# A change to a kernel

A Trainium2 kernel in raw Bass. Each change is traced through the code before it is run; then its result is given, and at the end why.

## The inputs

From the reference program:

~~~python
D_MODEL = 1024
BATCH = 1
SEQ = 512
DEPTH = 2
DEC_BATCH = 8
DEC_SEQ = 1
PAST_LEN = 4096
PAGE_SIZE = 128
RET_HEADS = 4
RET_DK = 256
RET_DV = 512
RET_QK = RET_HEADS * RET_DK
RET_V = RET_HEADS * RET_DV
RET_CHUNK = 128
ROPE_THETA = 10000.0
LRU_WIDTH = 1280
LRU_BLOCKS = 16
LRU_BLOCK = LRU_WIDTH // LRU_BLOCKS
LRU_C = 8.0
CONV_W = 4
D_FF = -(-8 * D_MODEL // (3 * 256)) * 256
EPS = 1e-6
IN_SIZES = (RET_QK, RET_QK, RET_V, RET_V, LRU_WIDTH, LRU_WIDTH, D_MODEL, D_MODEL)
IN_TOTAL = sum(IN_SIZES)
IN_SPLITS = tuple(int(s) for s in np.cumsum(IN_SIZES)[:-1])
kernel_name = "retention_rglru_gated_hybrid_step"
_drawn_inputs = setup_inputs
def setup_inputs(seed: int = 0) -> dict:
    key = jax.random.key(seed)
    ks = jax.random.split(key, 24)
    f32 = jnp.float32
    def nrm(k, shape, s):
        return jax.random.normal(k, shape, f32) * s
    u = jax.random.uniform(ks[15], (DEPTH, LRU_WIDTH), f32, minval=0.9, maxval=0.999)
    a0 = u ** (1.0 / LRU_C)
    lam = jnp.log(a0) - jnp.log1p(-a0)
    return {
        "x_prompt": nrm(ks[0], (BATCH, SEQ, D_MODEL), 1.0),
        "x_sample": nrm(ks[1], (DEC_BATCH, DEC_SEQ, D_MODEL), 1.0),
        "state_ret": nrm(ks[2], (DEPTH, DEC_BATCH, RET_HEADS, RET_DK, RET_DV), 0.5),
        "state_lru": nrm(ks[3], (DEPTH, DEC_BATCH, LRU_WIDTH), 0.5),
        "state_conv": nrm(ks[4], (DEPTH, DEC_BATCH, CONV_W - 1, LRU_WIDTH), 1.0),
        "w_in": nrm(ks[5], (DEPTH, D_MODEL, IN_TOTAL), D_MODEL ** -0.5),
        "norm_mix": 1.0 + nrm(ks[6], (DEPTH, D_MODEL), 0.02),
        "gn_gain": 1.0 + nrm(ks[7], (DEPTH, RET_V), 0.02),
        "w_ret_out": nrm(ks[8], (DEPTH, RET_V, D_MODEL), RET_V ** -0.5),
        "conv_w": nrm(ks[9], (DEPTH, CONV_W, LRU_WIDTH), CONV_W ** -0.5),
        "conv_b": nrm(ks[10], (DEPTH, LRU_WIDTH), 0.02),
        "lru_wa": nrm(ks[11], (DEPTH, LRU_BLOCKS, LRU_BLOCK, LRU_BLOCK), LRU_BLOCK ** -0.5),
        "lru_ba": nrm(ks[12], (DEPTH, LRU_WIDTH), 0.02),
        "lru_wx": nrm(ks[13], (DEPTH, LRU_BLOCKS, LRU_BLOCK, LRU_BLOCK), LRU_BLOCK ** -0.5),
        "lru_bx": nrm(ks[14], (DEPTH, LRU_WIDTH), 0.02),
        "lru_lambda": lam,
        "w_lru_out": nrm(ks[16], (DEPTH, LRU_WIDTH, D_MODEL), LRU_WIDTH ** -0.5),
        "b_gate": nrm(ks[17], (DEPTH, 2, D_MODEL), 0.02),
        "w_o": nrm(ks[18], (DEPTH, D_MODEL, D_MODEL), D_MODEL ** -0.5),
        "norm_ffn": 1.0 + nrm(ks[19], (DEPTH, D_MODEL), 0.02),
        "w_gate_up": nrm(ks[20], (DEPTH, D_MODEL, 2 * D_FF), D_MODEL ** -0.5),
        "w_down": nrm(ks[21], (DEPTH, D_FF, D_MODEL), D_FF ** -0.5),
        "norm_final": 1.0 + nrm(ks[22], (D_MODEL,), 0.02),
    }
def setup_inputs(seed=0):
    import zlib
    import numpy as np
    out = dict(_drawn_inputs(seed))
    spreads = {}
    factors = {'gn_gain': 5.757,
     'lru_ba': 8.0,
     'lru_bx': 7.574,
     'b_gate': 8.0,
     'norm_ffn': 2.772,
     'norm_final': 2.784}
    for name, (base, spread) in spreads.items():
        noise = np.random.default_rng([zlib.crc32(name.encode()), seed]).standard_normal(out[name].shape)
        drawn = base * np.exp(spread * noise) if base else spread * noise
        out[name] = __import__('jax').numpy.asarray(drawn.astype(out[name].dtype))
    for name, factor in factors.items():
        out[name] = (out[name] * factor).astype(out[name].dtype)
    return out
~~~

## The kernel

This version passes the check below. Parts that the changes do not touch are left out, as marked.

~~~python
from contextlib import ExitStack
import concourse.bass as bass
from concourse import mybir
F32 = mybir.dt.float32
F32R = mybir.dt.float32r
ACT = mybir.ActivationFunctionType
ALU = mybir.AluOpType
AX = mybir.AxisListType
P = 128
DEPTH, DM, SEQ, NS = 2, 1024, 512, 8
TOK = SEQ + NS
HALF = TOK // 2
MT = DM // P
HEADS, DK, DV = 4, 256, 512
KT, VT = DK // P, DV // P
TT = SEQ // P
LW, CW, NBLK = 1280, 4, 16
LT = LW // P
GROUPS = 2
GT = LT // GROUPS
DFF = 2816
FH = 2
FT = DFF // P // FH
EPS = 1e-6
UW = 8 * P
BLK = LW // NBLK
BAND = [sorted({(b * BLK + e) // P for b in range(t * P // BLK, (t * P + P - 1) // BLK + 1)
                for e in (0, BLK - 1)}) for t in range(GT)]
QK, GATES = 2 * KT, VT
YG_UNIT = [(MT + 2 * len(BAND[t])) // 2 for t in range(GT)]
MG_UNIT = (2 * MT + GT) // 3
LRU_GATES = [n for t in range(GT) for n in (YG_UNIT[t],) * 2]
assert MG_UNIT * 3 == 2 * MT + GT
K_DOWN = (6, FT - 6)
U_HEAD = QK + VT + GATES + MT // 2
RUNS = ([(HEADS * U_HEAD, (MT,))]
        + [(1, (MT,) * GT + tuple(LRU_GATES) + (MT,) * GT), (MT, (GT,)), (1, tuple(LRU_GATES)),
           (MT, (MG_UNIT,) * 3), (MT, (MT,))] + [(2 * FT, (MT,)), (MT, K_DOWN)] * FH)
B_LRU = HEADS * U_HEAD
X_EARLY = 2
B_X = [[B_LRU + t - (MT // 2 if t < X_EARLY else 0) for t in range(GT)],
       [B_LRU + 3 * GT + t for t in range(GT)]]
B_Y = [B_LRU + GT, B_LRU + 4 * GT + MT]
B_OUT = B_LRU + 4 * GT
B_MERGE = B_LRU + 6 * GT + MT
B_WO = B_MERGE + 3 * MT
B_FFN = B_WO + MT
U_FFN = 2 * FT + 2 * MT
UNITS = B_FFN + FH * U_FFN
assert UNITS == sum(n * len(w) for n, w in RUNS)
T_HEAD = QK + VT + GATES + 2 + MT
C_LRU = HEADS * T_HEAD
C_X = [[C_LRU + t - (MT if t < X_EARLY else 0) for t in range(GT)],
       [C_LRU + 4 * GT + t for t in range(GT)]]
C_Y = [C_LRU + GT, C_LRU + 5 * GT + MT]
C_OUT = C_LRU + 5 * GT
C_MERGE = C_LRU + 8 * GT + MT
C_WO = C_MERGE + 3 * MT
C_FFN = C_WO + MT
T_FFN = 2 * FT + MT
TILES = C_FFN + FH * T_FFN
TILE0 = 2
TG = [0, 1, 4, 2]
T_MEAN, T_VAR = 3, 5
UG = [0, 1, 3, 2]
assert UNITS % 2 == TILES % 2 == U_HEAD % 2 == T_HEAD % 2 == C_MERGE % 2 == B_MERGE % 2 == MT // 2 % 2 == 0
N_SC, N_TK, N_VS, N_TV, N_AT, N_ST = 0, 4, 6, 7, 11, 15
AUX_USES = 17
BANK = [0, 1, 2, 3, 0, 1, 2, 3, 0, 1, 2, 0, 1, 2, 0, 1, 2]
BANK_SO = 3
PREV = [max([m for m in range(n) if BANK[m] == BANK[n]], default=None) for n in range(AUX_USES)]
ST_OFF = [sum(SEQ - P * i for i in range(j)) for j in range(TT + 1)]
SRING, VRING = 4, 2
SUSES = [len(range(r, NS, SRING)) for r in range(SRING)]
PC_GN, PC_CW, PC_CB, PC_BA, PC_BX, PC_BG, PC_SP = 0, 16, 56, 66, 76, 86, 102
PCOLS = 112
def build(nc, wstream, xt, params, norms, tables, dec, kdt, slru, sconv, sret, ident,
          yt, ret_p, ret_s, lru_o, conv_p, conv_s, vscr):
    ctx = ExitStack()
    with ctx:
        def sb(name, shape, dt=F32):
            return ctx.enter_context(nc.sbuf_tensor(name, shape, dt))
        def sem(name):
            return ctx.enter_context(nc.semaphore(name))
        X = sb("residual", [P, MT, TOK])
        XH = sb("x_high", [P, MT, TOK], F32R)
        XL = sb("x_low", [P, MT, TOK], F32R)
        WR = sb("w_raw", [P, 2, UW])
        WH = sb("w_high", [P, 2, UW], F32R)
        WL = sb("w_low", [P, 2, UW], F32R)
        ACC = sb("ret_acc", [P, MT, TOK])
        COS = sb("cos_r", [P, TOK])
        SIN = sb("sin_r", [P, TOK])
        DEC = sb("decay", [P, SEQ])
        RINV = sb("rinv", [P, TOK])
        ONES = sb("ones", [P, P])
        ID = sb("ident_sb", [P, P])
        PAR = sb("params_all", [P, DEPTH, PCOLS])
        CUR = sb("params_cur", [P, PCOLS])
        NRM = sb("norms_all", [P, 2 * DEPTH + 1, MT])
        GAIN = sb("gain_cur", [P, MT])
        GAIN2 = GAIN[:, :].rearrange("p (n two) -> p two n", two=2)
        KDT = sb("kd_all", [P, HEADS, TT + 1])
        KDC = sb("kd_cur", [P, TT + 1])
        GNC = sb("gn_cur", [P, VT])
        SLR = sb("state_lru_sb", [P, LT, NS])
        SCV = sb("state_conv_sb", [P, LT, CW - 1, NS])
        LRO = sb("lru_out_sb", [P, LT, NS + 1])
        CVP = sb("conv_p_sb", [P, LT, CW - 1])
        CVS = sb("conv_s_sb", [P, LT, CW - 1, NS])
        EPST2 = sb("eps", [P, 2])
        EPST, TOUCH = EPST2[:, 0:1], EPST2[:, 1:2]
        KSC = sb("k_sample", [P, KT, NS])
        R_HEAD = 4 * KT * TOK + 2 * TT * DV + 2 * TT * DK + 2 * ST_OFF[TT]
        R = sb("split_scratch", [P, max(R_HEAD, 2 * FT * TOK, (2 * MT - 1) * TOK + 2 * GT * TOK)], F32R)
        def rview(off, a, b):
            return R[:, off:off + a * b].rearrange("p (a b) -> p a b", a=a)
        QH, QL, KH, KL = (rview(i * KT * TOK, KT, TOK) for i in range(4))
        o = 4 * KT * TOK
        VH, VL = rview(o, TT, DV), rview(o + TT * DV, TT, DV)
        OGH, OGL = rview(o, VT, TOK), rview(o + VT * TOK, VT, TOK)
        o += 2 * VT * TOK
        KDH, KDL = rview(o, TT, DK), rview(o + TT * DK, TT, DK)
        o += 2 * TT * DK
        STH, STL = R[:, o:o + ST_OFF[TT]], R[:, o + ST_OFF[TT]:o + 2 * ST_OFF[TT]]
        XCH, XCL = (rview(i * GT * TOK, GT, TOK) for i in range(2))
        GLH, GLL = (rview((2 * MT - 1 + i * GT) * TOK, GT, TOK) for i in range(2))
        MH, ML = rview(0, MT, TOK), rview(MT * TOK, MT, TOK)
        AH, AL = rview(0, FT, TOK), rview(FT * TOK, FT, TOK)
        sizes = [("qk", 2 * KT * TOK), ("vo", VT * TOK), ("sg", VT * TOK), ("rt", 2 * TOK),
                 ("s", 3 * KT * DV), ("t", KT * DV), ("vb", VRING * DV), ("s3", KT * DV), ("sum", TOK)]
        FA = sb("scratch", [P, sum(n for _, n in sizes)])
# ... lines 133 to 136 left out
        def fview(off, a, b):
            return FA[:, off:off + a * b].rearrange("p (a b) -> p a b", a=a)
        QF, KF = fview(at["qk"], KT, TOK), fview(at["qk"] + KT * TOK, KT, TOK)
        SQ4 = fview(at["t"], VT, TOK)
        VF = OF = fview(at["vo"], VT, TOK)
        SG = fview(at["sg"], VT, TOK)
        STF = FA[:, at["sg"]:at["sg"] + ST_OFF[TT]]
        RT = fview(at["rt"], 2, TOK)
        SF = fview(at["rt"], KT, DV)
        SS = [fview(at["s"] + r * KT * DV, KT, DV) for r in range(3)] + [fview(at["s3"], KT, DV)]
        TS = [fview(at["t"], KT, DV), fview(at["rt"], KT, DV)]
        VB = fview(at["vb"], VRING, DV)
        VS = FA[0:NS, at["t"]:at["t"] + DV]
        SUM = RSTD = FA[:, at["sum"]:at["sum"] + TOK]
        SSQ = FA[:, at["s3"]:at["s3"] + TOK]
        SQT = fview(at["rt"], 2, TOK)
        e_, z_, z2, acc = (DEC[:, LT * i:LT * (i + 1)] for i in range(4))
        ACCL = fview(0, MT, TOK)
        o = MT * TOK
        XCF = fview(o, GT, TOK)
        o += GT * TOK
        LA, IX, YF, AF = (fview(o + 2 * i * TOK, 2, TOK) for i in range(4))
        o += 8 * TOK
        DF, HF, XR = (FA[:, o + i * TOK:o + (i + 1) * TOK] for i in range(3))
        assert o + 3 * TOK <= pos
        ZM = fview(MT * TOK, 4, TOK)
        MG = FA[:, (MT + 4) * TOK:(MT + 5) * TOK]
        BG = CUR[:, PC_BG:PC_BG + 2 * MT].rearrange("p (w n two) -> p w two n", w=2, two=2)
        FG = fview(0, 2, TOK)
        FF = FA[:, 2 * TOK:3 * TOK]
        PP = ctx.enter_context(nc.psum_tensor("proj", [P, 2, 2, 512], F32))
        AUX = ctx.enter_context(nc.psum_tensor("aux", [P, 4, 512], F32))
        names = ("go_pool go_pe setup_ld boot w_split w_used p_done t_free "
                 "rope_done qk_high qk_low st_high st_low aux_mm aux_free kv_high kv_low "
                 "vs_st dec_ld trig_ld silu_g t_mul s_new so_done gn_sum centred gn_sq gn_sd og_full og_high "
                 "og_low sfin_st sq_mm state_ld xc_full xc_high xc_low gate_r gate_i th_full d_full "
                 "w_sqrt y_gelu gl_full gl_high gl_low small_rd small_st sg_m mg_full mg_high mg_low "
                 "x_full x_sq x_high_s x_low_s x_sd f_silu f_full f_high f_low ones_ok y_full y_st").split()
        s = {n: sem(n) for n in names}
        w_ld = [sem(f"w_loaded{j}") for j in range(2)]
        s_ld = [sem(f"s_loaded{j}") for j in range(SRING)]
        s_st = [sem(f"s_stored{j}") for j in range(SRING)]
        x_ld = [sem(f"x_loaded{m}") for m in range(MT)]
        v_ld = [sem(f"vb_loaded{j}") for j in range(VRING)]
        def halves(ap):
            return ap.rearrange("p (t b) -> p t b", t=2)
        def pair_row(t, i, j):
            return t[:, :, :].rearrange("p (n two) t -> p two n t", two=2)[:, j, bass.ds(i, 1), :].rearrange(
                "p a t -> p (a t)")
        def slot(idx):
            return (TILE0 + idx) % 2
        def pp(idx):
            return PP[:, slot(idx), :, 0:HALF]
        def runs():
            base = 0
            for times, blocks in RUNS:
                if len(blocks) % 2 and times > 1:
                    times, blocks = times // 2, blocks * 2
                yield base, times, blocks
                base += times * len(blocks)
# ... lines 197 to 224 left out
                            pool.sem_inc(s["go_pool"], 1)
                            pool.tensor_scalar(WH[:, j, w], WR[:, j, w], 1.0, 0.0, ALU.mult, ALU.add)
                            pool.drain()
                            pool.tensor_tensor(WL[:, j, w], WR[:, j, w], WH[:, j, w].bitcast(F32),
                                               ALU.subtract).then_inc(s["w_split"], 1)
        @block.tensor
        def _(pe):
            def product(outs, w, blk, xs, first, last):
                started = blk
                for n, (wt, xi) in enumerate(((WH, 0), (WH, 1), (WL, 0))):
                    for out, x in zip(outs, xs):
                        m = pe.matmul(out, wt[:, w, blk * P:(blk + 1) * P], x[xi],
                                      start=first and n == 0, stop=last and n == 2)
                        if not started:
                            m.then_inc(s["w_used"], 1)
                            started = True
                return m
            def tile_begin(tb, idx):
                pe.wait_ge(s["t_free"], tb + (idx - 1))
            def unit_begin(ub, u):
                pe.wait_ge(s["w_split"], ub + (u + 3))
            def pairs(hi, lo, k):
                return [(hi[:, k, c * HALF:(c + 1) * HALF], lo[:, k, c * HALF:(c + 1) * HALF])
                        for c in range(2)]
            def whole(ub, u, tb, idx, hi, lo, made=None, count=0, midway=None):
                unit_begin(ub, u)
                tile_begin(tb, idx)
                outs = [PP[:, slot(idx), c, 0:HALF] for c in range(2)]
                for k in range(MT):
                    if made is not None:
                        pe.wait_ge(made, count + (k + 1))
                    if midway and k == MT // 2:
                        midway()
                    m = product(outs, u % 2, k, pairs(hi, lo, k), k == 0, k == MT - 1)
                m.then_inc(s["p_done"], 1)
            def spread(ub, u, size, tb, idx, hi, lo, ks, q):
                tile_begin(tb, idx)
                outs = [PP[:, slot(idx), c, 0:HALF] for c in range(2)]
                for k in ks:
                    if q % size == 0:
                        unit_begin(ub, u + q // size)
                    m = product(outs, (u + q // size) % 2, q % size, pairs(hi, lo, k),
                                k == ks[0], k == ks[-1])
                    q += 1
                m.then_inc(s["p_done"], 1)
                return q
            def column_sums(tb, idx, src):
                tile_begin(tb, idx)
                for c in range(2):
                    m = pe.matmul(PP[:, slot(idx), c, 0:HALF], ONES[:], src[:, c * HALF:(c + 1) * HALF],
                                  start=True, stop=True)
                m.then_inc(s["p_done"], 1)
            def norm_sums():
                for c in range(2):
                    m = pe.matmul(AUX[:, c, 0:HALF], ONES[:], SSQ[:, c * HALF:(c + 1) * HALF],
                                  start=True, stop=True)
                m.then_inc(s["sq_mm"], 1)
            pe.sem_inc(s["p_done"], TILE0)
            pe.sem_inc(s["w_used"], 2)
            pe.wait_ge(s["ones_ok"], 1)
            pe.wait_ge(s["setup_ld"], 16 * 4)
            with pe.Fori(0, DEPTH) as layer:
                ub0, tb0 = layer * UNITS, layer * TILES + TILE0
                def ret_out(hh, ub, u0, tb, i0):
                    for m_ in range(MT):
                        if m_ % 2 == 0:
                            unit_begin(ub, u0 + m_ // 2)
                        tile_begin(tb, i0 + m_)
                        outs = [PP[:, slot(i0 + m_), c, 0:HALF] for c in range(2)]
                        for k in range(VT):
                            if m_ == 0:
                                pe.wait_ge(s["og_low"], hh * VT + (k + 1 - VT))
                            m = product(outs, (u0 + m_ // 2) % 2, (m_ % 2) * VT + k, pairs(OGH, OGL, k),
                                        k == 0, k == VT - 1)
                        m.then_inc(s["p_done"], 1)
                def x_tile(g, t):
                    whole(ub0, B_X[g][t], tb0, C_X[g][t], XH, XL)
                def one_head(head, first):
                    hh = layer * HEADS + head
                    if first:
                        ub, tb, uv, v0 = ub0, tb0, QK, QK
                    else:
                        ub, tb = ub0 - MT // 2 + head * U_HEAD, tb0 - MT + head * T_HEAD
                        uv, v0 = QK + MT // 2, QK + MT
                    for i in range(QK):
                        if first and i == 0:
                            whole(ub, i, tb, i, XH, XL, s["x_low_s"], layer * (2 * MT))
                            norm_sums()
                        else:
                            whole(ub, i, tb, i, XH, XL)
                    if not first:
                        ret_out(hh, ub, QK, tb, QK)
                    for i in range(VT):
                        whole(ub, uv + i, tb, v0 + i, XH, XL)
                    pe.wait_ge(s["qk_low"], hh * 2 + 2)
                    def aux_begin(n):
                        if PREV[n] is not None:
                            pe.wait_ge(s["aux_free"], hh * AUX_USES + (PREV[n] + 1))
                    for j in range(TT):
                        aux_begin(N_SC + j)
                        for d in range(KT):
                            for n, (a, b) in enumerate(((KH, QH), (KH, QL), (KL, QH))):
                                m = pe.matmul(AUX[:, BANK[N_SC + j], 0:SEQ - j * P],
                                              a[:, d, j * P:(j + 1) * P], b[:, d, j * P:SEQ],
                                              start=d == n == 0, stop=d == KT - 1 and n == 2)
                        m.then_inc(s["aux_mm"], 1)
                    for i in range(TT // 2):
                        aux_begin(N_TK + i)
                        for j in range(2):
                            for d in range(KT):
                                m = pe.transpose(
                                    AUX[:, BANK[N_TK + i], (j * KT + d) * P:(j * KT + d + 1) * P],
                                    KF[:, d, (2 * i + j) * P:(2 * i + j + 1) * P], ID[:])
                        m.then_inc(s["aux_mm"], 1)
                    pe.wait_ge(s["t_free"], tb + (v0 + VT))
                    aux_begin(N_VS)
                    for e in range(VT):
# ... lines 342 to 344 left out
                    def v_by_token(j):
                        aux_begin(N_TV + j)
                        for e in range(VT):
                            m = pe.transpose(AUX[:, BANK[N_TV + j], e * P:(e + 1) * P],
                                             VF[:, e, j * P:(j + 1) * P], ID[:])
                        m.then_inc(s["aux_mm"], 1)
                    def gate(e, midway=None):
                        whole(ub, uv + VT + UG[e], tb, v0 + VT + TG[e], XH, XL, midway=midway)
                    def attend(e):
                        aux_begin(N_AT + e)
                        for j in range(TT):
                            for n, (a, b) in enumerate(((VH, STH), (VH, STL), (VL, STH))):
                                m = pe.matmul(AUX[:, BANK[N_AT + e], j * P:SEQ],
                                              a[:, j, e * P:(e + 1) * P],
                                              b[:, ST_OFF[j]:ST_OFF[j + 1]],
                                              start=j == n == 0, stop=j == TT - 1 and n == 2)
                        m.then_inc(s["aux_mm"], 1)
                    def final_state(d):
                        aux_begin(N_ST + d)
                        for j in range(TT):
                            for n, (a, b) in enumerate(((KDH, VH), (KDH, VL), (KDL, VH))):
                                m = pe.matmul(AUX[:, BANK[N_ST + d], :], a[:, j, d * P:(d + 1) * P],
                                              b[:, j, :], start=j == n == 0,
                                              stop=j == TT - 1 and n == 2)
                        m.then_inc(s["aux_mm"], 1)
                    def sample_out(b):
                        pe.wait_ge(s["s_new"], hh * NS + (b + 1))
                        for e in range(VT):
                            for d in range(KT):
                                m = pe.matmul(AUX[:, BANK_SO, e * NS + b:e * NS + b + 1],
                                              SS[b % SRING][:, d, e * P:(e + 1) * P],
                                              QF[:, d, SEQ + b:SEQ + b + 1],
                                              start=b == e == d == 0, stop=d == KT - 1,
                                              skip_group_check=True)
                        m.then_inc(s["so_done"], 1)
                    v_by_token(0)
                    gate(0)
# ... lines 382 to 394 left out
                    final_state(1)
                    pe.wait_ge(s["gn_sum"], hh * 2 + 1)
                    column_sums(tb, v0 + VT + T_MEAN, SUM)
                    gate(2)
                    pe.wait_ge(s["gn_sum"], hh * 2 + 2)
                    column_sums(tb, v0 + VT + T_VAR, SUM)
                one_head(0, True)
# ... lines 402 to 406 left out
                def y_gates(g):
                    for t in range(GT):
                        u, idx = B_Y[g] + 2 * t, C_Y[g] + 3 * t
                        q = spread(ub0, u, YG_UNIT[t], tb0, idx, XH, XL, range(MT), 0)
                        pe.wait_ge(s["xc_low"], layer * LT + (g * GT + BAND[t][-1] + 1))
                        for w in range(2):
                            q = spread(ub0, u, YG_UNIT[t], tb0, idx + 1 + w, XCH, XCL, BAND[t], q)
                def lru_out(u, units, idx, tiles):
                    pe.wait_ge(s["w_split"], ub0 + (u + 3) + units)
                    pe.wait_ge(s["t_free"], tb0 + (idx - 1) + tiles)
                    outs = [PP[:, slot(idx), c, 0:HALF] for c in range(2)]
                    for k in range(GT):
                        m = product(outs, u % 2, k, pairs(GLH, GLL, k), k == 0, k == GT - 1)
                    m.then_inc(s["p_done"], 1)
# ... lines 421 to 444 left out
                for f in range(FH):
# ... lines 446 to 453 left out
                    def down(i, j, meet=False):
                        idx = bt + 2 * FT + j
                        pe.wait_ge(s["t_free"], tb0 + (idx - 1) + 2 * i)
                        outs = [PP[:, slot(idx), c, 0:HALF] for c in range(2)]
                        k = 0
                        for v in range(2):
                            u = bu + 2 * FT + 2 * j + v
                            pe.wait_ge(s["w_split"], ub0 + (u + 3) + 4 * i)
                            for b in range(K_DOWN[v]):
                                if meet:
# ... lines 464 to 475 left out
        def _(dve):
            tt, ts, stt = dve.tensor_tensor, dve.tensor_scalar, dve.scalar_tensor_tensor
            def done(tb, idx):
                dve.wait_ge(s["p_done"], tb + (idx + 1))
            def norm_low(x, xh, xl, gain, j, first):
                if first:
                    ts(SSQ, SQT[:, j, :], 1.0, None, ALU.mult)
                else:
                    tt(SSQ, SSQ, SQT[:, j, :], ALU.add)
                return stt(xl, x, gain, xh.bitcast(F32), ALU.mult, ALU.subtract)
            def root_inverse(dst):
                return dve.reciprocal(dst, dst)
            dve.sem_inc(s["t_free"], TILE0)
            dve.memset(EPST, EPS).then_inc(s["boot"], 1)
            dve.memset(ACC[:], 0.0)
            dve.wait_ge(s["setup_ld"], 16 * 4)
            dve.tensor_copy(GAIN[:], NRM[:, 0, :])
            dve.drain().then_inc(s["boot"], 1)
            for m in range(MT):
                dve.wait_ge(s["x_high_s"], m + 1)
                norm_low(X[:, m, :], XH[:, m, :], XL[:, m, :], GAIN[:, m:m + 1], m % 2, m == 0
                         ).then_inc(s["x_low_s"], 1)
                dve.drain()
            with dve.Fori(0, DEPTH) as layer:
                tb0 = layer * TILES + TILE0
                nb = layer * (2 * MT)
                dve.drain()
                dve.tensor_copy(CUR[:], PAR[:, bass.ds(layer, 1), :].rearrange("p a n -> p (a n)"))
                dve.wait_ge(s["x_sd"], layer * 2 + 1)
                root_inverse(RINV[:])
                dve.drain()
                dve.wait_ge(s["trig_ld"], layer * 32 + 32)
                tt(COS[:], COS[:], RINV[:], ALU.mult)
                tt(SIN[:], SIN[:], RINV[:], ALU.mult)
                def ret_tail(hh):
                    dve.wait_ge(s["gn_sd"], hh)
                    root_inverse(RSTD).then_inc(s["t_free"], 1)
                    dve.drain()
                    for e in range(VT):
                        tt(SG[:, e, :], SG[:, e, :], RSTD, ALU.mult).then_inc(s["og_full"], 1)
                    dve.drain()
                def og_split(hh):
                    for e in range(VT):
                        dve.wait_ge(s["og_high"], hh * VT + (e + 1 - VT))
                        stt(OGL[:, e, :], SG[:, e, :], GNC[:, e:e + 1], OGH[:, e, :].bitcast(F32),
                            ALU.mult, ALU.subtract).then_inc(s["og_low"], 1)
                def ret_add(tb, i0, m_):
                    done(tb, i0 + m_)
                    tt(halves(ACC[:, m_, :]), pp(i0 + m_), halves(ACC[:, m_, :]), ALU.add
                       ).then_inc(s["t_free"], 1)
                def one_head(head, first):
                    hh = layer * HEADS + head
                    tb, v0 = (tb0, QK) if first else (tb0 - MT + head * T_HEAD, QK + MT)
                    g0 = v0 + VT
                    dve.drain()
                    dve.tensor_copy(KDC[:], KDT[:, bass.ds(head, 1), :].rearrange("p a n -> p (a n)"))
                    if not first:
                        ret_tail(hh)
                    dve.wait_ge(s["sfin_st"], hh * 16 + 16)
                    def low(dst, src, hi, scale, n):
                        dve.wait_ge(s["qk_high"], hh * 2 + n)
                        stt(dst, src, scale, hi.bitcast(F32), ALU.mult, ALU.subtract
                            ).then_inc(s["qk_low"], 1)
                    def rotate(n, dst, meanwhile):
                        done(tb, n)
                        tt(halves(dst[:, 0, :]), pp(n), halves(COS[:]), ALU.mult)
                        tt(halves(dst[:, 1, :]), pp(n), halves(SIN[:]), ALU.mult).then_inc(s["t_free"], 1)
                        meanwhile()
                        done(tb, n + 1)
                        tt(halves(RT[:, 0, :]), pp(n + 1), halves(SIN[:]), ALU.mult)
                        tt(halves(RT[:, 1, :]), pp(n + 1), halves(COS[:]), ALU.mult).then_inc(s["t_free"], 1)
                        dve.drain()
                        tt(dst[:, 0, :], dst[:, 0, :], RT[:, 0, :], ALU.subtract)
                        tt(dst[:, 1, :], dst[:, 1, :], RT[:, 1, :], ALU.add).then_inc(s["rope_done"], 1)
                        dve.drain()
                    def new_gain():
                        if not first:
                            og_split(hh)
                            dve.drain()
                        dve.tensor_copy(GNC[:], CUR[:, bass.ds(head * VT + PC_GN, VT)])
# ... lines 556 to 563 left out
                    for e in range(VT):
                        done(tb, v0 + e)
                        tt(halves(VF[:, e, :]), pp(v0 + e), halves(RINV[:]), ALU.mult
                           ).then_inc(s["t_free"], 1)
                        if first and e == 0:
                            low(KL, KF, KH, DK ** -0.5, 2)
                    def aux(n):
                        dve.wait_ge(s["aux_mm"], hh * AUX_USES + (n + 1))
                    dve.wait_ge(s["dec_ld"], hh * 16 + 16)
                    for j in range(TT):
                        aux(N_SC + j)
# ... lines 575 to 583 left out
                    aux(N_VS)
                    ts(VS, AUX[0:NS, BANK[N_VS], :], 1.0, None, ALU.mult).then_inc(s["aux_free"], 1)
                    def v_low(j):
                        dve.wait_ge(s["kv_high"], hh * 2 * TT + (TT + j + 1))
                        tt(VL[:, j, :], AUX[:, BANK[N_TV + j], :], VH[:, j, :].bitcast(F32), ALU.subtract
                           ).then_inc(s["kv_low"], 1)
                        dve.drain().then_inc(s["aux_free"], 1)
# ... lines 591 to 598 left out
                    def gate(e):
                        done(tb, g0 + TG[e])
                        tt(halves(SG[:, e, :]), pp(g0 + TG[e]), halves(RINV[:]), ALU.mult
                           ).then_inc(s["t_free"], 1)
                    def new_state(b):
                        r = b % SRING
                        dve.wait_ge(s_ld[r], hh * (16 * SUSES[r]) + 16 * (b // SRING + 1))
                        dve.wait_ge(s["t_mul"], hh * NS + (b + 1))
                        stt(SS[r], SS[r], KDC[:, TT:TT + 1], TS[b % 2], ALU.mult, ALU.add
                            ).then_inc(s["s_new"], 1)
                    def attended(e):
                        aux(N_AT + e)
                        ts(OF[:, e, 0:SEQ], AUX[:, BANK[N_AT + e], :], 1.0, None, ALU.mult
                           ).then_inc(s["aux_free"], 1)
                    def final_state(d):
                        aux(N_ST + d)
                        ts(SF[:, d, :], AUX[:, BANK[N_ST + d], :], 1.0, None, ALU.mult
                           ).then_inc(s["aux_free"], 1)
# ... lines 617 to 623 left out
                    for e in range(VT):
                        attended(e)
                        new_state(VT + e)
                    dve.wait_ge(s["so_done"], hh * NS + NS)
                    ts(OF[:, :, SEQ:TOK], AUX[:, BANK_SO, 0:VT * NS].rearrange("p (e b) -> p e b", e=VT),
                       1.0, None, ALU.mult)
                    dve.drain()
                    dve.tensor_reduce(SUM, OF.rearrange("p e t -> p t e"), AX.X, ALU.add
                                      ).then_inc(s["gn_sum"], 1)
                    final_state(0)
                    done(tb, g0 + T_MEAN)
                    for e in range(VT):
                        m = stt(halves(OF[:, e, :]), pp(g0 + T_MEAN), -1.0 / DV, halves(OF[:, e, :]),
                                ALU.mult, ALU.add)
                        if e == VT // 2 - 1:
                            m.then_inc(s["centred"], 1)
                    m.then_inc(s["t_free"], 1)
                    dve.wait_ge(s["gn_sq"], hh * 2 + 2)
                    dve.tensor_reduce(SUM, SQ4.rearrange("p e t -> p t e"), AX.X, ALU.add
                                      ).then_inc(s["gn_sum"], 1)
                    gate(2)
                    final_state(1)
                    dve.wait_ge(s["silu_g"], hh * VT + VT)
                    tt(SG, SG, OF, ALU.mult)
                one_head(0, True)
# ... lines 649 to 652 left out
                def read_x(g, t, dst):
                    done(tb0, C_X[g][t])
                    tt(halves(dst), pp(C_X[g][t]), halves(RINV[:]), ALU.mult).then_inc(s["t_free"], 1)
                XR_EARLY = [XR, HF]
                def conv(g, t):
# ... lines 658 to 660 left out
                    def cw(j):
                        return CUR[:, PC_CW + c * CW + j:PC_CW + c * CW + j + 1]
# ... lines 663 to 679 left out
                def conv_low(g, t):
                    dve.drain()
                    dve.wait_ge(s["xc_high"], layer * LT + (g * GT + t + 1))
                    tt(XCL[:, t, :], XCF[:, t, :], XCH[:, t, :].bitcast(F32), ALU.subtract
                       ).then_inc(s["xc_low"], 1)
                lam = CUR[:, PC_SP:PC_SP + LT]
                def series(n):
                    tt(acc, acc, z2, ALU.mult)
                    dve.drain()
                    ts(acc, acc, 1.0 / n, None, ALU.add)
                    dve.drain()
                for r in range(SRING):
                    dve.wait_ge(s_st[r], (layer + 1) * (16 * SUSES[r] * HEADS) + 16)
                read_x(0, 0, XR_EARLY[0])
                og_split((layer + 1) * HEADS)
# ... lines 695 to 721 left out
                def read_y(g, t):
                    dve.drain()
                    done(tb0, C_Y[g] + 3 * t)
                    tt(halves(YF[:, t % 2, :]), pp(C_Y[g] + 3 * t), halves(RINV[:]), ALU.mult
                       ).then_inc(s["t_free"], 1)
                def use_gates(g, t):
                    b, c = t % 2, g * GT + t
                    dve.wait_ge(s["gate_r"], layer * LT + (c + 1))
                    ts(LA[:, b, :], LA[:, b, :], CUR[:, PC_SP + c:PC_SP + c + 1], None, ALU.mult
                       ).then_inc(s["t_free"], 1)
                    dve.wait_ge(s["gate_i"], layer * LT + (c + 1))
                    tt(IX[:, b, :], IX[:, b, :], XCF[:, t, :], ALU.mult).then_inc(s["t_free"], 1)
                def one_less_a2(g, t):
                    b = t % 2
                    dve.drain()
                    dve.wait_ge(s["th_full"], layer * LT + (g * GT + t + 1))
                    tt(DF, AF[:, b, :], AF[:, b, :], ALU.mult)
                    dve.drain()
                    stt(DF, DF, 1.0, LA[:, b, :], ALU.add, ALU.mult).then_inc(s["d_full"], 1)
# ... lines 741 to 754 left out
                def gated_low(g, t):
                    dve.drain()
                    dve.wait_ge(s["gl_high"], layer * LT + (g * GT + t + 1))
                    tt(GLL[:, t, :], YF[:, t % 2, :], GLH[:, t, :].bitcast(F32), ALU.subtract
                       ).then_inc(s["gl_low"], 1)
                def y_gates(g, first=None):
                    for t in range(GT):
                        read_y(g, t)
                        if t:
                            scan(g, t - 1)
                        elif first:
                            first()
                        use_gates(g, t)
                        if t:
                            gated_low(g, t - 1)
                        one_less_a2(g, t)
# ... lines 771 to 784 left out
                with dve.Fori(0, MT // 2) as i:
                    for j in range(2):
                        dve.wait_ge(s["p_done"], tb0 + (C_OUT + j + 1) + 2 * i)
                        ts(halves(pair_row(ACCL, i, j)), pp(C_OUT + j), 1.0, None, ALU.mult
                           ).then_inc(s["t_free"], 1)
                y_gates(1)
                scan(1, GT - 1)
                gated_low(1, GT - 1)
                dve.drain().then_inc(s["small_rd"], 1)
                with dve.Fori(0, MT // 2) as i:
                    for j in range(2):
                        idx = C_MERGE + 3 * j
                        dve.drain()
                        for w in range(2):
                            dve.wait_ge(s["p_done"], tb0 + (idx + w + 1) + 6 * i)
                            tt(halves(ZM[:, 2 * j + w, :]), pp(idx + w), halves(RINV[:]), ALU.mult
                               ).then_inc(s["t_free"], 1)
                        lru = pair_row(ACCL, i, j)
                        dve.wait_ge(s["sg_m"], layer * (2 * MT) + (2 * j + 2) + 4 * i)
                        tt(ZM[:, 2 * j, :], ZM[:, 2 * j, :], pair_row(ACC, i, j), ALU.mult)
                        dve.wait_ge(s["p_done"], tb0 + (idx + 3) + 6 * i)
                        tt(halves(lru), pp(idx + 2), halves(lru), ALU.add).then_inc(s["t_free"], 1)
                        dve.drain()
                        tt(ZM[:, 2 * j + 1, :], ZM[:, 2 * j + 1, :], lru, ALU.mult)
# ... lines 809 to 814 left out
                dve.memset(ACC[:], 0.0)
                def residual(tbi, idx, i, j, count, normed):
                    dve.wait_ge(s["p_done"], tbi + (idx + 1) + 2 * i)
                    xr = halves(pair_row(X, i, j))
                    m = tt(xr, pp(idx), xr, ALU.add)
                    m.then_inc(s["t_free"], 1)
                    if normed:
                        dve.drain().then_inc(s["x_full"], 1)
                        dve.wait_ge(s["x_high_s"], count + 2 * i)
                        x1, h1, l1 = (pair_row(v, i, j) for v in (X, XH, XL))
                        tt(SSQ, SSQ, SQT[:, j, :], ALU.add)
# ... lines 826 to 828 left out
                def next_norm(idx, n):
                    dve.drain()
                    dve.memset(SSQ, 0.0)
                    dve.tensor_copy(GAIN[:], NRM[:, bass.ds(layer * 2 + n, 1), :].rearrange("p a n -> p (a n)"))
                    dve.drain()
# ... lines 834 to 839 left out
                for f in range(FH):
# ... lines 841 to 843 left out
                    with dve.Fori(0, FT) as i:
                        for j in range(2):
                            idx = bt + j
                            dve.wait_ge(s["p_done"], tb0 + (idx + 1) + 2 * i)
                            tt(halves(FG[:, j, :]), pp(idx), halves(RINV[:]), ALU.mult
                               ).then_inc(s["t_free"], 1)
                        dve.drain()
                        dve.wait_ge(s["f_silu"], fb + 1 + i)
# ... lines 852 to 868 left out
        def _(act):
            copy, A = ACT.Copy, act.activation
            def apart():
                act.wait_ge(s["boot"], 1)
# ... lines 873 to 881 left out
            for m in range(MT):
                act.wait_ge(x_ld[m], 16)
                if m >= 2:
                    act.wait_ge(s["x_low_s"], m - 1)
                A(SQT[:, m % 2, :], X[:, m, :], ACT.Square)
                A(XH[:, m, :], X[:, m, :], copy, scale=GAIN[:, m:m + 1]).then_inc(s["x_high_s"], 1)
                act.drain()
            def norm_root(n):
                act.wait_ge(s["sq_mm"], n)
                A(halves(RINV[:]), AUX[:, 0:2, 0:HALF], ACT.Sqrt, bias=EPST, scale=1.0 / DM
                  ).then_inc(s["x_sd"], 1)
            with act.Fori(0, DEPTH) as layer:
                tb0 = layer * TILES + TILE0
                nb = layer * (2 * MT)
                act.dma_start(COS[:], tables[0]).then_inc(s["trig_ld"], 16)
                act.dma_start(SIN[:], tables[1]).then_inc(s["trig_ld"], 16)
                act.dma_start(SLR[:], slru[bass.ds(layer, 1)].rearrange("a p c b -> (a p) c b")
                              ).then_inc(s["state_ld"], 16)
                act.dma_start(SCV[:], sconv[bass.ds(layer, 1)].rearrange("a p c j b -> (a p) c j b")
                              ).then_inc(s["state_ld"], 16)
                norm_root(layer * 2 + 1)
                def ret_tail(hh, tb, var):
                    act.wait_ge(s["p_done"], tb + (var + 1))
                    A(halves(RSTD), pp(var), ACT.Sqrt, bias=EPST, scale=1.0 / DV
                      ).then_inc(s["gn_sd"], 1)
                    for e in range(VT):
                        act.wait_ge(s["og_full"], hh * VT + (e + 1 - VT))
                        A(OGH[:, e, :], SG[:, e, :], copy, scale=GNC[:, e:e + 1]).then_inc(s["og_high"], 1)
                def one_head(head, first):
                    hh = layer * HEADS + head
                    tb, v0 = (tb0, QK) if first else (tb0 - MT + head * T_HEAD, QK + MT)
                    g0 = v0 + VT
                    def state(dram, b):
                        return dram[bass.ds(layer, 1), b, bass.ds(head, 1)].rearrange(
                            "l h (d p) e -> p (l h d) e", p=P)
                    def load_state(b):
                        act.dma_start(SS[b % SRING], state(sret, b)).then_inc(s_ld[b % SRING], 16)
                    def load_vb(b):
                        act.dma_start(VB[:, b % VRING, :],
                                      vscr[b:b + 1, :].broadcast_to([P, DV])
                                      ).then_inc(v_ld[b % VRING], 16)
                    act.dma_start(DEC[:], dec[bass.ds(head, 1)].rearrange("a p n -> (a p) n")
                                  ).then_inc(s["dec_ld"], 16)
                    if not first:
                        ret_tail(hh, tb, -1)
                    for r in range(SRING):
                        act.wait_ge(s_st[r], hh * (16 * SUSES[r]) + 16)
                        load_state(r)
                    for n, (hi, full, scale) in enumerate(((QH, QF, 1.0), (KH, KF, DK ** -0.5))):
                        act.wait_ge(s["rope_done"], hh * 2 + (n + 1))
                        A(hi, full, copy, scale=scale).then_inc(s["qk_high"], 1)
                    for i in range(TT // 2):
                        act.wait_ge(s["aux_mm"], hh * AUX_USES + (N_TK + i + 1))
# ... lines 935 to 937 left out
                    act.wait_ge(s["aux_free"], hh * AUX_USES + (N_VS + 1))
                    act.dma_start(vscr[:, :], VS).then_inc(s["vs_st"], 16)
                    def v_high(j):
                        act.wait_ge(s["aux_mm"], hh * AUX_USES + (N_TV + j + 1))
                        A(VH[:, j, :], AUX[:, BANK[N_TV + j], :], copy).then_inc(s["kv_high"], 1)
                    v_high(0)
                    for j in range(TT):
                        w = slice(ST_OFF[j], ST_OFF[j + 1])
                        A(STH[:, w], STF[:, w], copy).then_inc(s["st_high"], 1)
                    act.wait_ge(s["vs_st"], hh * 16 + 16)
                    for b in range(VRING):
                        load_vb(b)
                    for j in range(1, TT):
                        v_high(j)
                    def silu(e):
                        act.wait_ge(s["t_free"], tb + (g0 + TG[e] + 1))
                        A(SG[:, e, :], SG[:, e, :], ACT.Silu).then_inc(s["silu_g"], 1)
                    for b in range(NS):
                        act.wait_ge(v_ld[b % VRING], hh * (16 * NS // VRING) + 16 * (b // VRING + 1))
                        if b >= 2:
                            act.wait_ge(s["s_new"], hh * NS + (b - 1))
                        A(TS[b % 2][:, 0, :], VB[:, b % VRING, :], copy, scale=KSC[:, 0, b:b + 1])
                        A(TS[b % 2][:, 1, :], VB[:, b % VRING, :], copy, scale=KSC[:, 1, b:b + 1]
                          ).then_inc(s["t_mul"], 1)
                        if b + VRING < NS:
                            act.wait_ge(s["t_mul"], hh * NS + (b + 1))
                            load_vb(b + VRING)
                        if SRING - 1 <= b < NS - 1:
                            n = b + 1 - SRING
                            act.wait_ge(s_st[n % SRING], hh * (16 * SUSES[n % SRING]) + 16 * (n // SRING + 2))
                            act.wait_ge(s["so_done"], hh * NS + (n + 1))
                            load_state(b + 1)
                        if b:
                            act.wait_ge(s["s_new"], hh * NS + b)
                            act.dma_start(state(ret_s, b - 1), SS[(b - 1) % SRING]
                                          ).then_inc(s_st[(b - 1) % SRING], 16)
                        if b in (1, 2, 3):
                            silu((0, 1, 3)[b - 1])
                    act.wait_ge(s["s_new"], hh * NS + NS)
                    act.dma_start(state(ret_s, NS - 1), SS[(NS - 1) % SRING]
                                  ).then_inc(s_st[(NS - 1) % SRING], 16)
                    half = VT // 2
                    act.wait_ge(s_st[SRING - 1], (hh + 1) * (16 * SUSES[SRING - 1]) + 16)
                    act.wait_ge(s["centred"], hh + 1)
                    A(SQ4[:, 0:half, :], OF[:, 0:half, :], ACT.Square).then_inc(s["gn_sq"], 1)
                    act.wait_ge(s["t_free"], tb + (g0 + T_MEAN + 1))
                    A(SQ4[:, half:VT, :], OF[:, half:VT, :], ACT.Square).then_inc(s["gn_sq"], 1)
                    silu(2)
                    act.wait_ge(s["aux_free"], hh * AUX_USES + (N_ST + KT))
# ... lines 987 to 995 left out
                def conv_high(g, t):
                    act.wait_ge(s["xc_full"], layer * LT + (g * GT + t + 1))
                    A(XCH[:, t, :], XCF[:, t, :], copy).then_inc(s["xc_high"], 1)
                def gated_high(g, t):
                    act.wait_ge(s["gl_full"], layer * LT + (g * GT + t + 1))
                    A(GLH[:, t, :], YF[:, t % 2, :], copy).then_inc(s["gl_high"], 1)
                def y_gates(g):
                    for t in range(GT):
# ... lines 1004 to 1010 left out
                        if t:
                            gated_high(g, t - 1)
                        act.wait_ge(s["t_free"], tb0 + (idx + 2))
                        A(AF[:, b, :], LA[:, b, :], ACT.Exp, scale=-1.0)
                        act.drain()
# ... lines 1016 to 1035 left out
                with act.Fori(0, MT // 2) as i:
                    for j in range(2):
                        for w in range(2):
                            act.wait_ge(s["t_free"], tb0 + (C_MERGE + 3 * j + w + 1) + 6 * i)
                            apart()
                            A(ZM[:, 2 * j + w, :], ZM[:, 2 * j + w, :], ACT.Sigmoid,
# ... lines 1042 to 1045 left out
                def normed(full, high, i, j):
                    act.wait_ge(s["x_full"], full + 2 * i)
                    act.wait_ge(s["x_low_s"], high - 2 + 2 * i)
                    apart()
                    x1, h1 = pair_row(X, i, j), pair_row(XH, i, j)
                    A(SQT[:, j, :], x1, ACT.Square)
                    A(h1, x1, copy, scale=GAIN2[:, j, bass.ds(i, 1)]).then_inc(s["x_high_s"], 1)
                    act.drain()
# ... lines 1054 to 1058 left out
                for f in range(FH):
                    bt = C_FFN + f * T_FFN
                    fb = layer * (FH * FT) + f * FT
                    with act.Fori(0, FT) as i:
                        act.wait_ge(s["t_free"], tb0 + (bt + 1) + 2 * i)
                        A(FG[:, 0, :], FG[:, 0, :], ACT.Silu).then_inc(s["f_silu"], 1)
                        act.wait_ge(s["f_full"], fb + 1 + i)
# ... lines 1066 to 1076 left out
            act.wait_ge(s["small_st"], 48 * DEPTH + 16)
            act.wait_ge(s["sfin_st"], 16 * DEPTH * HEADS + 16)
            act.wait_ge(s["vs_st"], 16 * DEPTH * HEADS)
            for r in range(SRING):
                act.wait_ge(s_st[r], 16 * SUSES[r] * DEPTH * HEADS + 16)
def weight_units(np, w_in, w_ret_out, wa, wx, w_lru_out, w_o, w_gate_up, w_down):
    off = np.cumsum([0, HEADS * DK, HEADS * DK, HEADS * DV, HEADS * DV, LW, LW, DM])
    out = np.zeros((DEPTH * UNITS, P, UW), np.float32)
    n = 0
    def tile(w, col, rows, put=0):
        for i, r in enumerate(rows):
            out[n, :, (put + i) * P:(put + i + 1) * P] = w[r * P:(r + 1) * P, col:col + P]
    def spread(size, tiles):
        nonlocal n
        blocks = [(w, col, r) for w, col, rows in tiles for r in rows]
        for q, (w, col, r) in enumerate(blocks):
            tile(w, col, [r], q % size)
            if q % size == size - 1:
                n += 1
        assert len(blocks) % size == 0
    for l in range(DEPTH):
        def ret_out(h):
            nonlocal n
            for m in range(0, MT, 2):
                for j in range(2):
                    tile(w_ret_out[l], (m + j) * P, range(h * VT, (h + 1) * VT), j * VT)
                n += 1
# ... lines 1104 to 1117 left out
        def x_branch(g, t0, t1):
            nonlocal n
            for t in range(t0, t1):
                tile(w_in[l], off[4] + g * wide + t * P, range(MT))
                n += 1
        def y_gates(g):
            gates = []
            for w in (wa, wx):
                full = np.zeros((wide, wide), np.float32)
                for b in range(NBLK // GROUPS):
                    full[b * BLK:(b + 1) * BLK, b * BLK:(b + 1) * BLK] = w[l, g * (NBLK // GROUPS) + b]
                gates.append(full)
            for t in range(GT):
                spread(YG_UNIT[t], [(w_in[l], off[5] + g * wide + t * P, range(MT))]
                       + [(full, t * P, BAND[t]) for full in gates])
# ... lines 1133 to 1175 left out
def kernel(x_prompt, x_sample, state_ret, state_lru, state_conv, w_in, norm_mix, gn_gain, w_ret_out,
# ... lines 1177 to 1184 left out
    def chan(a):
        a = arr(a)
        return np.moveaxis(a.reshape(a.shape[:-1] + (-1, P)), -1, -2)
# ... lines 1188 to 1207 left out
    for name, a in ins.items():
        a = np.ascontiguousarray(a)
        arrays["in_" + name] = a
        aps[name] = nc.dram_tensor("in_" + name, a.shape, F32, kind="ExternalInput").ap()
    for name, shape in outs.items():
        aps[name] = nc.dram_tensor("out_" + name, shape, F32, kind="ExternalOutput").ap()
    aps["vscr"] = nc.dram_tensor("v_rows", (NS, DV), F32, kind="Internal").ap()
# ... lines 1215 to 1227 left out
~~~

## The check

Each version is built for the chip and then run in the instruction-level simulator with its race detector on. The run must end, and the outputs must be finite and agree with the reference within bounds. A version can fail by a data race, a semaphore race, a deadlock, NaN or inf, wrong values, a read of memory that it has not written, or a refusal by the build. The simulator fills memory that was never written with NaN and refuses most reads of bytes that still belong to an earlier tile.

## Change 1, to the kernel above

~~~diff
--- before.py
+++ after.py
@@ -168,7 +168,7 @@
         AUX = ctx.enter_context(nc.psum_tensor("aux", [P, 4, 512], F32))
         names = ("go_pool go_pe setup_ld boot w_split w_used p_done t_free "
                  "rope_done qk_high qk_low st_high st_low aux_mm aux_free kv_high kv_low "
-                 "vs_st dec_ld trig_ld silu_g t_mul s_new so_done gn_sum centred gn_sq gn_sd og_full og_high "
+                 "vs_st dec_ld trig_ld silu_g t_mul s_new so_done gn_sum centred gn_sq gn_sd var_rd og_full og_high "
                  "og_low sfin_st sq_mm state_ld xc_full xc_high xc_low gate_r gate_i th_full d_full "
                  "w_sqrt y_gelu gl_full gl_high gl_low small_rd small_st sg_m mg_full mg_high mg_low "
                  "x_full x_sq x_high_s x_low_s x_sd f_silu f_full f_high f_low ones_ok y_full y_st").split()
@@ -246,9 +246,12 @@
             def pairs(hi, lo, k):
                 return [(hi[:, k, c * HALF:(c + 1) * HALF], lo[:, k, c * HALF:(c + 1) * HALF])
                         for c in range(2)]
-            def whole(ub, u, tb, idx, hi, lo, made=None, count=0, midway=None):
+            def whole(ub, u, tb, idx, hi, lo, made=None, count=0, midway=None, variances=None):
                 unit_begin(ub, u)
-                tile_begin(tb, idx)
+                if variances is not None:
+                    pe.wait_ge(s["var_rd"], variances)
+                else:
+                    tile_begin(tb, idx)
                 outs = [PP[:, slot(idx), c, 0:HALF] for c in range(2)]
                 for k in range(MT):
                     if made is not None:
@@ -298,7 +301,8 @@
                                         k == 0, k == VT - 1)
                         m.then_inc(s["p_done"], 1)
                 def x_tile(g, t):
-                    whole(ub0, B_X[g][t], tb0, C_X[g][t], XH, XL)
+                    whole(ub0, B_X[g][t], tb0, C_X[g][t], XH, XL,
+                          variances=(layer + 1) * HEADS if g == 0 and t == 1 else None)
                 def one_head(head, first):
                     hh = layer * HEADS + head
                     if first:
@@ -311,7 +315,7 @@
                             whole(ub, i, tb, i, XH, XL, s["x_low_s"], layer * (2 * MT))
                             norm_sums()
                         else:
-                            whole(ub, i, tb, i, XH, XL)
+                            whole(ub, i, tb, i, XH, XL, variances=hh if i == 1 and not first else None)
                     if not first:
                         ret_out(hh, ub, QK, tb, QK)
                     for i in range(VT):
@@ -904,6 +908,7 @@
                     act.wait_ge(s["p_done"], tb + (var + 1))
                     A(halves(RSTD), pp(var), ACT.Sqrt, bias=EPST, scale=1.0 / DV
                       ).then_inc(s["gn_sd"], 1)
+                    act.drain().then_inc(s["var_rd"], 1)
                     for e in range(VT):
                         act.wait_ge(s["og_full"], hh * VT + (e + 1 - VT))
                         A(OGH[:, e, :], SG[:, e, :], copy, scale=GNC[:, e:e + 1]).then_inc(s["og_high"], 1)
~~~

### Trace

1. Hunks in order.
   - Names: one semaphore, `var_rd`, is added.
   - `whole` gains `variances`. When it is set, `pe.wait_ge(s["var_rd"], variances)` replaces `tile_begin(tb, idx)`.
   - `x_tile` passes `(layer + 1) * HEADS` for g=0, t=1 only.
   - `one_head` on PE passes `hh` for i=1 in heads that are not first.
   - ACT's `ret_tail` gains `act.drain().then_inc(s["var_rd"], 1)` after the Sqrt that reads `pp(var)`.
   - Touched memory is PP slot 1. No buffer or shape changes.

2. Which wait is lost? `tile_begin` is `pe.wait_ge(s["t_free"], tb + (idx - 1))`. With `TILE0` = 2 folded into tb and 2 pre-added to t_free, this asks that tile idx-2 has been freed. For i=1 that is tile -1 of the head. T_HEAD = 4+4+4+2+8 = 22. The first head uses tb0, v0=4, g0=8, so its variance tile is 8+5 = 13. Head 1 has tb = tb0-8+22 = tb0+14, so its tile -1 is tile 13. Head 2 has tb0+36, and head 1's variance tile is 14+16+5 = 35, again tile -1. Head 3 has tb0+58, with head 2's variance tile at 36+21 = 57. The replaced wait therefore always concerned the variance tile.

3. Slots: slot(1) = 3%2 = 1 and slot(-1) = 1%2 = 1, and tb-tb0 is even in every head. Tile 1 reuses exactly the two banks of the variance tile. Who reads them? ACT does, by `A(halves(RSTD), pp(var), ACT.Sqrt, ...)`. DVE's freeing instruction, `root_inverse(RSTD).then_inc(s["t_free"], 1)`, works on RSTD in SBUF and does not touch PSUM. Waiting for the ACT read alone is enough for these banks.

4. Does the new increment prove that the ACT read is over? It sits on a drain after the Sqrt. The Trainium skill's PSUM page says a trailing nop is no completion signal, but a drain waits for the engine to go fully idle. The increment is on a drain, so the bank read is complete and the PE write cannot collide with it.

5. Counts: can a stale var_rd satisfy the wait? ACT's `ret_tail` runs once per non-first head, at its beginning. In layer 0, head 1 makes var_rd 1 and PE waits hh=1. Head 2 gives 2 against 2, and head 3 gives 3 against 3. The tail after the heads should give 4, against (0+1)*4 = 4 for `x_tile(0, 1)`. Layer 1 starts at 4; its first head passes None because `not first` is false. Its head 1 has hh = 5, met by the fifth increment, and heads 2 and 3 use 6 and 7. The x tile uses 8. Each wait needs precisely the increment of its own variance tile.

6. The tail call on ACT after the last head is in unprinted lines. Printed evidence for it: DVE calls `og_split((layer + 1) * HEADS)`, which waits for og_high up to (layer+1)*16. Only the ACT tail writes og_high, and it must have run four times per layer for that. Each such run now passes the drain, because the increment is inside the same function. The fourth increment exists.

7. x tile addresses: C_LRU = 88, so C_X[0][0] = 80 and C_X[0][1] = 81. Head 3's variance tile is 58+16+5 = 79. slot(81) = 83%2 = 1 and slot(79) = 81%2 = 1. `X_EARLY` = 2 covers t=0 and t=1. For g=1, t=1 the condition `g == 0 and t == 1` is false, so the old wait stays. The exact call site on PE is not printed, but the tile numbers fix it directly after 80 for consistent p_done counting.

8. Could an older reader of slot 1 still be active, since t_free covered all earlier tiles too? Tile -3, the mean tile (index 3 past g0), is read by DVE in four `stt` and freed after the last. The variance `column_sums` does `tile_begin` with v0+VT+5, requiring the mean tile freed. PE executed that wait earlier in its own stream, so the DVE readers of slot 1 are already ordered.

9. What else did the dropped wait order? It also held PE until DVE had done the reciprocal on RSTD. Tile 1 reads WH, WL, XH and XL, and writes PP slot 1. None of these is RSTD/SUM. The next PE read of SUM is the head's mean sum, behind `pe.wait_ge(s["gn_sum"], hh * 2 + 1)`, which DVE increments after its reciprocal. Tile 2 waits t_free ≥ tb+1, meaning tile 0 is freed, and in DVE order that follows the reciprocal. So from tile 2 onward the old ordering is back. For the x case the following tiles restore it equally.

10. Does an earlier p_done from tile 1 mislead a waiter? ACT's tail waits p_done ≥ tb, reached by tile -1. DVE waits `done(tb, 0)` and then `done(tb, 1)`. All are thresholds on increments from PE alone, in order. If tile 1 finishes before DVE's reciprocal, `done(tb, 1)` is only met sooner. Its reader is DVE itself, later in its queue. In the head, ACT's `silu` waits on t_free and its QH and KH copies on rope_done, whose values do not change.

11. Weight ring: `unit_begin(ub, u)` stays ahead of the new wait, and w_used is still posted by the first matmul. Could Pool or the loader overwrite a unit too soon? w_used advances only with the matmuls that finish reading it, so an earlier tile is safe. The loader lines are not printed, but their handshake is by w_split/w_used and its counts are unaltered.

12. Cycle check: PE's tile 1 waits on var_rd, which waits on p_done of the variance tile, issued earlier by PE. In ACT order the increment precedes the og_full waits, and before it in the non-first head come only a DMA start, the p_done wait and the Sqrt. It depends on less than t_free did, since t_free itself needed gn_sd from this same Sqrt. No new cycle forms.

13. Added drain's neighbours: before it is Sqrt with `then_inc(gn_sd)`, after it the copies into OGH. It holds up ACT only. DVE's reciprocal starts on gn_sd and writes RSTD, which the drain does not read.

14. Operands: `variances` is either a loop expression or None, tested by `is not None`; the same forms, `hh * 2 + 1` and `(layer + 1) * (...)`, appear in other waits. `drain().then_inc` is an existing form on DVE. The names list plus the arrays stay near 90 semaphores, under the 256 on the core, of which some are reserved.

15. Weighing: the riskiest new access is PE's write of tile 1 (and tile 81) into slot 1 while DVE may still invert RSTD. It is closed by `act.drain().then_inc(s["var_rd"], 1)` for the sole PSUM reader, with counts matching in both layers. No fault was found; the remaining doubt is in the unprinted calls after the heads. The forecast is a pass.

Verdict before the run: it passes the check (chance of passing: 94 in 100).

### Result

The version passed the check.

## Why change 1 passed

A near version failed with a semaphore race:

~~~text
SemaphoreRace: DVE (I-7342) increments semaphore 107:t_free from 16 to 17 and is not ordered after PE (I-2407)'s wait for it >= 16, which can be met by Activation (I-9072) (incremented it to 16) and also by this update: on hardware the wait may pass after either.
~~~

From that version to this one:

~~~diff
--- before.py
+++ after.py
@@ -169,5 +169,5 @@
         names = ("go_pool go_pe setup_ld boot w_split w_used p_done t_free "
                  "rope_done qk_high qk_low st_high st_low aux_mm aux_free kv_high kv_low "
-                 "vs_st dec_ld trig_ld silu_g t_mul s_new so_done gn_sum centred gn_sq gn_sd og_full og_high "
+                 "vs_st dec_ld trig_ld silu_g t_mul s_new so_done gn_sum centred gn_sq gn_sd var_rd og_full og_high "
                  "og_low sfin_st sq_mm state_ld xc_full xc_high xc_low gate_r gate_i th_full d_full "
                  "w_sqrt y_gelu gl_full gl_high gl_low small_rd small_st sg_m mg_full mg_high mg_low "
@@ -247,7 +247,10 @@
                 return [(hi[:, k, c * HALF:(c + 1) * HALF], lo[:, k, c * HALF:(c + 1) * HALF])
                         for c in range(2)]
-            def whole(ub, u, tb, idx, hi, lo, made=None, count=0, midway=None):
+            def whole(ub, u, tb, idx, hi, lo, made=None, count=0, midway=None, variances=None):
                 unit_begin(ub, u)
-                tile_begin(tb, idx)
+                if variances is not None:
+                    pe.wait_ge(s["var_rd"], variances)
+                else:
+                    tile_begin(tb, idx)
                 outs = [PP[:, slot(idx), c, 0:HALF] for c in range(2)]
                 for k in range(MT):
@@ -299,5 +302,6 @@
                         m.then_inc(s["p_done"], 1)
                 def x_tile(g, t):
-                    whole(ub0, B_X[g][t], tb0, C_X[g][t], XH, XL)
+                    whole(ub0, B_X[g][t], tb0, C_X[g][t], XH, XL,
+                          variances=(layer + 1) * HEADS if g == 0 and t == 1 else None)
                 def one_head(head, first):
                     hh = layer * HEADS + head
@@ -312,5 +316,5 @@
                             norm_sums()
                         else:
-                            whole(ub, i, tb, i, XH, XL)
+                            whole(ub, i, tb, i, XH, XL, variances=hh if i == 1 and not first else None)
                     if not first:
                         ret_out(hh, ub, QK, tb, QK)
@@ -510,5 +514,5 @@
                 def ret_tail(hh):
                     dve.wait_ge(s["gn_sd"], hh)
-                    root_inverse(RSTD)
+                    root_inverse(RSTD).then_inc(s["t_free"], 1)
                     dve.drain()
                     for e in range(VT):
@@ -905,5 +909,5 @@
                     A(halves(RSTD), pp(var), ACT.Sqrt, bias=EPST, scale=1.0 / DV
                       ).then_inc(s["gn_sd"], 1)
-                    act.drain().then_inc(s["t_free"], 1)
+                    act.drain().then_inc(s["var_rd"], 1)
                     for e in range(VT):
                         act.wait_ge(s["og_full"], hh * VT + (e + 1 - VT))
~~~

The easiest place to break is the order between PE's tile 1 and ACT's read of the variance tile, both in PP slot 1.

In the near version `act.drain().then_inc(s["t_free"], 1)` counted that tile free while DVE counted the others. With `tb0` = 2, head 1 has `tb` = 16, so PE's `tile_begin(tb, 1)` waited for 16. DVE needed only `gn_sd`, set by the Sqrt before the drain. Its next increment (likely tile 0's, in `rotate`) was therefore not ordered after ACT's. The message says so: the wait for >= 16 can be met by Activation or by DVE's update. The rule comes from the message: a wait must not be satisfiable by either of two unordered increments.

Here DVE counts the variance tile itself, by `root_inverse(RSTD).then_inc(s["t_free"], 1)`, before tile 0's increment in its own stream. For the bank's release ACT now raises `var_rd` in place of `t_free`, once per tail, and PE waits for `hh`, or `(layer + 1) * HEADS` at x tile 1. That increment sits on a drain behind the Sqrt, which the Trainium skill's PSUM page accepts as completion. Tile 2 waits for `tb + 1` of `t_free`, which comes after DVE's reciprocal.

On a chip. No chip run of this version is shown, and a pass in the simulator leaves that open.

The trace in hindsight. The forecast was right. Steps 4 and 5 decided it: the drain proves the PSUM read is over, and each `var_rd` threshold matches one increment (1, 2, 3, 4, then 5 to 8). Steps 8 and 9 cover the other orders that the dropped wait gave. No step says outright that `t_free` is counted by DVE alone around this tile, the point on which the near version failed; step 9 only leans on "in DVE order".

Step 13 is false in "It holds up ACT only": PE's tile 1 also waits for that drain, through `pe.wait_ge(s["var_rd"], variances)`.

Step 11 is false in "w_used advances only with the matmuls that finish reading it": `product` puts the increment on the first matmul of a unit's block 0, so it shows that the unit before has been read, not this one. The change leaves these increments and their order on PE as they were.

Steps 6, 7 and 11 leaned partly on left-out call sites and loader lines; the simulator run shows no fault there.

To carry over. When a tile's release is split between two engines, check that each semaphore's competing increments near a threshold are ordered, after one another or after the wait, and that the PSUM reader's own completed signal gates the bank's next writer, with its count matched at each use.
